# A change to a kernel

A Trainium2 kernel in raw Bass. Each change is traced through the code before it is run; then its result is given, and at the end why.

## The inputs

From the reference program:

~~~python
D_MODEL = 1024
BATCH = 1
SEQ = 1024
DEPTH = 1
HEAD_DIM = 64
N_DIFF_HEADS = 4
DIFF_V_DIM = 2 * HEAD_DIM
N_FOX_HEADS = 8
DIFF_WIDTH = N_DIFF_HEADS * DIFF_V_DIM
FOX_WIDTH = N_FOX_HEADS * HEAD_DIM
MIX_WIDTH = DIFF_WIDTH + FOX_WIDTH
ROT_DIM = HEAD_DIM // 4
ROPE_THETA = 500000.0
Q_BLOCK = 128
DQ_W = N_DIFF_HEADS * 2 * HEAD_DIM
DK_W = N_DIFF_HEADS * 2 * HEAD_DIM
DV_W = DIFF_WIDTH
FQ_W = FOX_WIDTH
FK_W = FOX_WIDTH
FV_W = FOX_WIDTH
FF_W = N_FOX_HEADS
IN_WIDTH = DQ_W + DK_W + DV_W + FQ_W + FK_W + FV_W + FF_W
IN_SPLITS = [DQ_W, DQ_W + DK_W, DQ_W + DK_W + DV_W, DQ_W + DK_W + DV_W + FQ_W,
             DQ_W + DK_W + DV_W + FQ_W + FK_W, DQ_W + DK_W + DV_W + FQ_W + FK_W + FV_W]
N_EXPERTS = 32
TOP_K = 4
D_EXPERT = D_MODEL
SWIGLU_ALPHA = 1.702
SWIGLU_LIMIT = 7.0
MOE_BLOCK = 128
PLE_DIM = 256
NORM_EPS = 1e-5
kernel_name = "hymba_style_diff_fox_moe_block"
_drawn_inputs = setup_inputs
def setup_inputs(seed: int = 0) -> dict:
    key = jax.random.key(seed)
    ks = jax.random.split(key, 24)
    nrm = jax.random.normal
    L, D, E, I = DEPTH, D_MODEL, N_EXPERTS, D_EXPERT
    return {
        "x": nrm(ks[0], (BATCH, SEQ, D), jnp.float32),
        "p": nrm(ks[1], (L, BATCH, SEQ, PLE_DIM), jnp.float32),
        "positions": (jnp.arange(SEQ, dtype=jnp.int32)[None, :]
                      + jax.random.randint(ks[2], (BATCH, 1), 0, 4096, dtype=jnp.int32)),
        "g_attn": 1.0 + 0.02 * nrm(ks[3], (L, D), jnp.float32),
        "w_in": nrm(ks[4], (L, D, IN_WIDTH), jnp.float32) * D ** -0.5,
        "lambda_q1": 0.1 * nrm(ks[5], (L, HEAD_DIM), jnp.float32),
        "lambda_k1": 0.1 * nrm(ks[6], (L, HEAD_DIM), jnp.float32),
        "lambda_q2": 0.1 * nrm(ks[7], (L, HEAD_DIM), jnp.float32),
        "lambda_k2": 0.1 * nrm(ks[8], (L, HEAD_DIM), jnp.float32),
        "g_subln": 1.0 + 0.02 * nrm(ks[9], (L, DIFF_V_DIM), jnp.float32),
        "b_forget": 2.0 + 0.5 * nrm(ks[10], (L, N_FOX_HEADS), jnp.float32),
        "w_out": nrm(ks[11], (L, MIX_WIDTH, D), jnp.float32) * MIX_WIDTH ** -0.5,
        "g_moe": 1.0 + 0.02 * nrm(ks[12], (L, D), jnp.float32),
        "w_router": nrm(ks[13], (L, D, E), jnp.float32) * D ** -0.5,
        "b_router": 0.01 * nrm(ks[14], (L, E), jnp.float32),
        "w_e1": nrm(ks[15], (L, E, D, 2 * I), jnp.float32) * D ** -0.5,
        "b_e1": 0.01 * nrm(ks[16], (L, E, 2 * I), jnp.float32),
        "w_e2": nrm(ks[17], (L, E, I, D), jnp.float32) * I ** -0.5,
        "b_e2": 0.01 * nrm(ks[18], (L, E, D), jnp.float32),
        "g_ple": 1.0 + 0.02 * nrm(ks[19], (L, D), jnp.float32),
        "w_ple_gate": nrm(ks[20], (L, D, D), jnp.float32) * D ** -0.5,
        "w_ple_proj": nrm(ks[21], (L, PLE_DIM, D), jnp.float32) * PLE_DIM ** -0.5,
        "g_final": 1.0 + 0.02 * nrm(ks[22], (D,), jnp.float32),
    }
def setup_inputs(seed=0):
    import zlib
    import numpy as np
    out = dict(_drawn_inputs(seed))
    spreads = {}
    factors = {'lambda_q1': 32.06, 'b_e1': 8.0, 'b_e2': 8.0, 'g_ple': 45.312, 'g_final': 7.969}
    for name, (base, spread) in spreads.items():
        noise = np.random.default_rng([zlib.crc32(name.encode()), seed]).standard_normal(out[name].shape)
        drawn = base * np.exp(spread * noise) if base else spread * noise
        out[name] = __import__('jax').numpy.asarray(drawn.astype(out[name].dtype))
    for name, factor in factors.items():
        out[name] = (out[name] * factor).astype(out[name].dtype)
    return out
~~~

## The kernel

This version passes the check below. Parts that the changes do not touch are left out, as marked.

~~~python
from contextlib import ExitStack
import numpy as np
import concourse.bass as bass
from concourse import mybir
F32 = mybir.dt.float32
F32R = mybir.dt.float32r
I32 = mybir.dt.int32
U32 = mybir.dt.uint32
ALU = mybir.AluOpType
ACT = mybir.ActivationFunctionType
AX = mybir.AxisListType
ds = bass.ds
P = 128
D = 1024
T = 1024
KD = D // P
NT = T // P
# ... lines 18 to 49 left out
def phase_prepare(nc, dram, g, sem):
    with ExitStack() as ctx:
        def sb(name, shape, dt=F32):
            return ctx.enter_context(nc.sbuf_tensor(name, shape, dt))
        def ps(name, shape, dt=F32):
            return ctx.enter_context(nc.psum_tensor(name, shape, dt))
# ... lines 56 to 76 left out
        turned = [ps(f"turned{j}", [P, KD, P]) for j in range(2)]
        z_ps = ps("z_ps", [N_FOX, T])
        xT, ident = g["xT"], g["ident"]
        block = ctx.enter_context(nc.Block())
        @block.sync
        def _(sp):
            sp.dma_start(ident[:, :], dram["c_ident"]).then_inc(sem("a_ident"), 16)
# ... lines 84 to 128 left out
        def _(pe):
            pe.wait_ge(sem("a_ident"), 16)
            with pe.Fori(0, NT // 2) as i:
                for j in range(2):
                    pe.wait_ge(sem("a_xs"), 2 * i + j + 1)
                    pe.wait_ge(sem("a_turned_free"), 2 * i + j + 1)
                    for k in range(KD):
                        ins = nc.tensor.transpose(turned[j][:, k, :], x_scaled[j][:, k * P:(k + 1) * P], ident[:, :])
# ... lines 137 to 139 left out
            for h in range(2):
                for k in range(KD):
                    ins = nc.tensor.matmul(z_ps[:, h * 512:(h + 1) * 512], w_f[:, k, :],
                                           xT[:, k, h * 512:(h + 1) * 512], start=k == 0, stop=k == KD - 1)
            ins.then_inc(sem("a_zps"), 1)
        @block.vector
        def _(dve):
# ... lines 147 to 149 left out
            with dve.Fori(0, NT // 2) as i:
                for j in range(2):
                    dve.wait_ge(sem("a_ssq"), 2 * i + j + 1)
                    nc.vector.tensor_scalar(rstd[:, j:j + 1], ssq[:, j:j + 1], 1.0 / D, EPS, ALU.mult, ALU.add).then_inc(sem("a_mean"), 1)
                for j in range(2):
                    dve.wait_ge(sem("a_rstd"), 2 * i + j + 1)
                    nc.vector.tensor_scalar(x_scaled[j][:, :], x_in[j][:, :], rstd[:, j:j + 1], None,
                                            ALU.mult).then_inc(sem("a_xs"), 1)
                    dve.wait_ge(sem("a_xs"), 2 * i + j + 1)
                    dve.sem_inc(sem("a_x_free"), 1)
                for j in range(2):
                    dve.wait_ge(sem("a_turned"), 2 * i + j + 1)
                    nc.vector.tensor_tensor(xT[:, :, ds((2 * i + j) * P, P)], turned[j][:, :, :],
                                            g_attn[:, :].unsqueeze(2).broadcast_to([P, KD, P]),
                                            ALU.mult).then_inc(sem("a_turned_free"), 1)
            own = Steps(dve, sem("a_dve"))
            dve.wait_ge(sem("a_zps"), 1)
            dve.wait_ge(sem("a_bf"), 16)
            own.step(nc.vector.memset(ones8[:, :], 1.0))
            nc.vector.tensor_scalar(z[:, :], z_ps[:, :], b_f[:, 0:1], None, ALU.add).then_inc(sem("a_z"), 1)
            dve.wait_ge(sem("a_z"), 1)
            nc.vector.scalar_tensor_tensor(z_l[:, :], z[:, :], -1.0, z[:, :], ALU.mult, ALU.min).then_inc(sem("a_z"), 1)
            dve.wait_ge(sem("a_ze"), 1)
            nc.vector.tensor_scalar(z_e[:, :], z_e[:, :], 1.0, None, ALU.add).then_inc(sem("a_z"), 1)
            dve.wait_ge(sem("a_zl"), 1)
            own.step(nc.vector.tensor_scalar(z[:, :], z[:, :], 0.0, None, ALU.min))
            own.step(nc.vector.tensor_tensor(z_l[:, :], z_l[:, :], z[:, :], ALU.subtract))
            nc.vector.tensor_tensor_scan(z_e[:, :], ones8[:, :], z_l[:, :], 0.0, ALU.mult, ALU.add).then_inc(sem("a_negc"), 1)
            dve.wait_ge(sem("a_lam"), 64)
            for n in range(2):
                nc.vector.tensor_tensor_reduce(lam_junk[:, :], lam_in[:, 2 * n, :], lam_in[:, 2 * n + 1, :], 1.0, 0.0,
                                               ALU.mult, ALU.add, lam_s[:, n:n + 1]).then_inc(sem("a_lams"), 1)
                dve.wait_ge(sem("a_lams"), n + 1)
            dve.wait_ge(sem("a_lame"), 1)
            own.step(nc.vector.tensor_tensor(g["neg_lam"][:, :], lam_e[:, 1:2], lam_e[:, 0:1], ALU.subtract))
            own.step(nc.vector.tensor_scalar(g["neg_lam"][:, :], g["neg_lam"][:, :], -LAMBDA_INIT, None, ALU.add))
            dve.wait_ge(sem("a_gain"), 16)
            own.step(nc.vector.tensor_scalar(g["gain"][:, :], g["gain"][:, :], 1.0 - LAMBDA_INIT, None, ALU.mult))
            dve.wait_ge(sem("a_pos"), 16)
            dve.wait_ge(sem("a_inv"), 16)
            own.step(nc.vector.tensor_copy(ang[:, :], pos_i[:, :]))
            own.step(nc.vector.tensor_scalar(ang[:, :], ang[:, :], inv_freq[:, 0:1], None, ALU.mult))
            for n, quarter in enumerate((0.0, 0.25)):
                own.step(nc.vector.tensor_scalar(turns[:, :], ang[:, :], float(1 / (2 * np.pi)), quarter, ALU.mult, ALU.add))
                own.step(nc.vector.tensor_scalar(turns[:, :], turns[:, :], ROUND, None, ALU.add))
                own.step(nc.vector.tensor_scalar(turns[:, :], turns[:, :], ROUND, None, ALU.subtract))
                if n:
                    dve.wait_ge(sem("a_sin"), 1)
                own.step(nc.vector.scalar_tensor_tensor(reduced[:, :], turns[:, :], -TWO_PI_1, ang[:, :], ALU.mult, ALU.add))
                own.step(nc.vector.scalar_tensor_tensor(reduced[:, :], turns[:, :], -TWO_PI_2, reduced[:, :], ALU.mult, ALU.add))
                own.step(nc.vector.scalar_tensor_tensor(reduced[:, :], turns[:, :], -TWO_PI_3, reduced[:, :], ALU.mult, ALU.add))
                own.step(nc.vector.tensor_scalar(reduced[:, :], reduced[:, :], quarter * 2 * np.pi, None, ALU.add))
                nc.vector.tensor_scalar(reduced[:, :], reduced[:, :], PI_BELOW, -PI_BELOW, ALU.min, ALU.max).then_inc(sem("a_red"), 1)
def phase_attention(nc, dram, g, sem, diff):
    tag = "d" if diff else "f"
    q0, k0, v0 = (DQ0, DK0, DV0) if diff else (FQ0, FK0, FV0)
    NH = 4
    with ExitStack() as ctx:
        def sb(name, shape, dt=F32):
            return ctx.enter_context(nc.sbuf_tensor(f"{tag}_{name}", shape, dt))
        def ps(name, shape, dt=F32):
            return ctx.enter_context(nc.psum_tensor(f"{tag}_{name}", shape, dt))
        def s(name):
            return sem(f"{tag}_{name}")
        w_qkv = [sb(f"w_qkv{j}", [P, 3, KD, P]) for j in range(2)]
        q_raw = sb("q_raw", [P, T])
        k_raw = sb("k_raw", [P, T])
        qT = sb("qT", [P, T]) if diff else q_raw
        kT = sb("kT", [P, T]) if diff else k_raw
        v = sb("v", [P, NT, P])
        prob = [[sb(f"prob{b}{m}", [P, T]) for m in range(2)] for b in range(2)]
        probT = [[sb(f"probT{b}{m}", [P, NT, P]) for m in range(1 if diff else 2)] for b in range(2)]
        stat = sb("stat", [P, NT, 2, 5])
        o_row = sb("o_row", [P, NT, P])
        o_sq = sb("o_sq", [P, NT, P])
        o_ss = sb("o_ss", [P, NT])
        if diff:
            zeros = sb("zeros", [P, D])
        if not diff:
            negc = [sb(f"negc{m}", [P, T]) for m in range(2)]
# ... lines 230 to 236 stand in the diff
        wr = dram["w_in"][0].rearrange("(k p) n -> p k n", p=P)
        block = ctx.enter_context(nc.Block())
        @block.sync
        def _(sp):
            with sp.Fori(0, NH // 2) as i:
                for j in range(2):
                    sp.wait_ge(s("w_free"), 2 * i + j + 1)
                    for n, c0 in enumerate((q0, k0, v0)):
                        sp.dma_start(w_qkv[j][:, n, :, :], wr[:, :, ds((2 * i + j) * P + c0, P)]).then_inc(s(f"w{j}"), 16)
                    if diff:
                        share = NPASS * BR // NH
                        sp.wait_ge(s("zeros"), 1)
                        sp.dma_start(dram["y"][ds((2 * i + j) * share, share), :].rearrange("(n p) d -> p n d", p=P),
                                     zeros[:, :].unsqueeze(1).broadcast_to([P, share // P, D])).then_inc(s("cleared"), 16)
                    if not diff:
                        sp.wait_ge(s("negc_free"), 2 * i + j + 1)
                        for m in range(2):
                            sp.dma_start(negc[m][:, :], dram["negc"][ds((2 * i + j) * 2 + m, 1), :].broadcast_to([P, T])
                                         ).then_inc(s("negc"), 16)
            if diff:
                sp.wait_ge(s("cleared"), 16 * NH)
        @block.tensor
        def _(pe):
            pe.sem_inc(s("w_free"), 2)
            with pe.Fori(0, NH // 2) as i:
                for j in range(2):
                    n_head = 2 * i + j
                    pe.wait_ge(s(f"w{j}"), 48 * i + 48)
                    for n in range(2):
                        pe.wait_ge(s("score_free"), (n_head + 1) * 2 * NT)
                        for h in range(2):
                            for k in range(KD):
                                ins = nc.tensor.matmul(score[n][:, h * 512:(h + 1) * 512], w_qkv[j][:, n, k, :],
                                                       xT[:, k, h * 512:(h + 1) * 512], start=k == 0, stop=k == KD - 1)
# ... lines 271 to 293 stand in the diff
                            for m in range(2):
                                if step:
                                    pe.wait_ge(s("score_free"), (n_head + 1) * 2 * NT + 2 * step - 1 + m)
                                for c in range(0, width, 512):
                                    ins = nc.tensor.matmul(score[m][:, c:min(c + 512, width)],
                                                           qT[m * HD:(m + 1) * HD, step * P:(step + 1) * P],
# ... lines 300 to 326 stand in the diff
                        ins = nc.tensor.transpose(turned[:, t, :], o_row[:, t, :], ident[:, :])
                    ins.then_inc(s("o_turned"), 1)
# ... lines 329 to 334 stand in the diff
                    act.wait_ge(s("proj"), 2 * n_head + 1)
# ... lines 336 to 343 stand in the diff
                            for m in range(2):
                                act.wait_ge(s("negmax"), (n_head * NT + step) * 2 + m + 1)
# ... lines 346 to 351 stand in the diff
                                act.wait_ge(s("turned"), (n_head * NT + b) * nm + m + 1)
                                if b >= 2:
                                    act.wait_ge(s("o"), n_head * NT + b - 1)
                                nc.scalar.activation(probT[b % 2][m][:, 0:b + 1, :], turned[:, 0:b + 1, :], ACT.Copy
                                                     ).then_inc(s("probT"), 1)
                                act.wait_ge(s("probT"), (n_head * NT + b) * nm + m + 1)
                                act.sem_inc(s("turned_free"), 1)
                    act.wait_ge(s("o_turned"), n_head + 1)
                    out = mixT[:, ds(n_head + (0 if diff else N_DIFF), 1), :].rearrange("p a t -> p (a t)")
                    nc.scalar.activation(out, turned[:, :, :].rearrange("p a t -> p (a t)"), ACT.Copy,
                                         scale=g["gain"][:, 0:1] if diff else 1.0).then_inc(s("turned_free"), 1)
        @block.gpsimd
        def _(pool):
            if diff:
                nc.gpsimd.memset(zeros[:, :], 0.0).then_inc(s("zeros"), 1)
                with pool.Fori(0, NH // 2) as i:
# ... lines 368 to 374 stand in the diff
            else:
                pool.sem_inc(s("negc_free"), 1)
                with pool.Fori(0, NH // 2) as i:
                    for j in range(2):
                        n_head = 2 * i + j
                        for m in range(2):
                            pool.wait_ge(s("negc"), 32 * n_head + 32)
                            nc.gpsimd.tensor_tensor(negc_d[m][:, :, :], negc[m][:, :].rearrange("p (a t) -> p a t", t=P),
                                                    g["mask"][:, T - P:T].unsqueeze(1).broadcast_to([P, NT, P]),
                                                    ALU.add).then_inc(s("negc_d"), 1)
        @block.vector
        def _(dve):
            dve.sem_inc(s("score_free"), 2 * NT)
            dve.sem_inc(s("o_free"), 2)
            per = DVE_STEPS_DIFF if diff else DVE_STEPS_FOX
            with dve.Fori(0, NH // 2) as i:
                own = Steps(dve, s("dve"), i * per)
                for j in range(2):
                    n_head = 2 * i + j
                    if diff:
                        for n, to in enumerate((qT, kT)):
                            dve.wait_ge(s("rotated"), 2 * n_head + n + 1)
                            own.step(nc.vector.tensor_tensor(prob[0][n][:, :], score[n][:, :], g["sin"][:, :], ALU.mult))
                            dve.wait_ge(s("cos"), 2 * n_head + n + 1)
                            nc.vector.tensor_tensor(to[:, :], to[:, :], prob[0][n][:, :], ALU.add).then_inc(s("roped"), 1)
                    else:
                        dve.wait_ge(s("negc_d"), 2 * n_head + 2)
                    def normalise(b):
                        dve.wait_ge(s("exp"), (n_head * NT + b) * 2 + 2)
                        w = (b + 1) * P
                        own.step(nc.vector.reciprocal(stat[:, b, :, 4:5], stat[:, b, :, 3:4]))
                        own.step(nc.vector.tensor_tensor(stat[:, b, 1, 4:5], stat[:, b, 1, 4:5], g["neg_lam"][:, :], ALU.mult))
                        own.step(nc.vector.tensor_scalar(prob[b % 2][1][:, 0:w], prob[b % 2][1][:, 0:w],
                                                         stat[:, b, 1, 4:5], None, ALU.mult))
                        nc.vector.scalar_tensor_tensor(prob[b % 2][0][:, 0:w], prob[b % 2][0][:, 0:w], stat[:, b, 0, 4:5],
                                                       prob[b % 2][1][:, 0:w], ALU.mult, ALU.add).then_inc(s("prob"), 1)
# ... lines 411 to 421 stand in the diff
                        own.step(ins)
                        dve.sem_inc(s("o_free"), 1)
                    dve.wait_ge(s("turned_free"), n_head * (nm * NT + 1) + 1)
                    for step in range(NT + 2):
                        if diff and 1 <= step <= NT:
                            normalise(step - 1)
                        if step < NT:
                            width = (step + 1) * P
                            for m in range(2):
                                dve.wait_ge(s("score"), (n_head * NT + step) * 2 + m + 1)
                                if step >= 2:
                                    dve.wait_ge(s("turned"), (n_head * NT + step - 2) * nm + min(m, nm - 1) + 1)
                                p = prob[step % 2][m]
                                st = stat[:, step, m, :]
                                settle(dve, s)
                                if diff:
                                    own.step(nc.vector.tensor_tensor_reduce(
                                        p[:, 0:width], score[m][:, 0:width], g["mask"][:, T - width:T], 1.0, 3 * NEG,
                                        ALU.add, ALU.max, st[:, 0:1]))
                                    last = st[:, 0:1]
                                else:
                                    own.step(nc.vector.tensor_tensor_reduce(
                                        p[:, width - P:width], score[m][:, width - P:width], negc_d[m][:, step, :], 1.0, 3 * NEG,
                                        ALU.add, ALU.max, st[:, 0:1]))
                                    last = st[:, 0:1]
                                    if step:
                                        settle(dve, s)
                                        own.step(nc.vector.tensor_tensor_reduce(
                                            p[:, 0:width - P], score[m][:, 0:width - P], negc[m][:, 0:width - P], 1.0, st[:, 0:1],
                                            ALU.add, ALU.max, st[:, 1:2]))
                                        last = st[:, 1:2]
                                dve.sem_inc(s("score_free"), 1)
                                nc.vector.tensor_scalar(st[:, 2:3], last, -1.0, None, ALU.mult).then_inc(s("negmax"), 1)
                        if step >= 2:
                            collect(step - 2)
                    if diff:
                        own.step(nc.vector.tensor_tensor(o_sq[:, :, :], o_row[:, :, :], o_row[:, :, :], ALU.mult))
                        own.step(nc.vector.tensor_reduce(o_ss[:, :], o_sq[:, :, :], AX.X, ALU.add))
                        nc.vector.tensor_scalar(o_ss[:, :], o_ss[:, :], 1.0 / P, EPS, ALU.mult, ALU.add).then_inc(s("mean"), 1)
                        dve.wait_ge(s("rstd"), n_head + 1)
                        nc.vector.tensor_tensor(o_row[:, :, :], o_row[:, :, :],
                                                o_ss[:, :].unsqueeze(2).broadcast_to([P, NT, P]), ALU.mult).then_inc(s("o_row"), 1)
                    else:
                        dve.sem_inc(s("o_row"), 1)
                        dve.sem_inc(s("negc_free"), 1)
                assert own.n == per, own.n
DVE_STEPS_DIFF = 2 * (2 + 3 * NT + 2 * NT + NT + 2)
DVE_STEPS_FOX = 2 * (2 * NT + 2 * (NT - 1) + 3 * NT)
def phase_route(nc, dram, g, sem):
    with ExitStack() as ctx:
        def sb(name, shape, dt=F32):
            return ctx.enter_context(nc.sbuf_tensor(f"c_{name}", shape, dt))
        def ps(name, shape, dt=F32):
            return ctx.enter_context(nc.psum_tensor(f"c_{name}", shape, dt))
        def s(name):
            return sem(f"c_{name}")
        w_out = sb("w_out", [P, KD, D])
        w_r = sb("w_r", [P, KD, E_])
        b_r = sb("b_r", [P, E_])
        g_moe = sb("g_moe", [P, D])
        before = sb("before", [P, P])
        ones = sb("ones", [P, P])
        tokens = sb("tokens", [P, NT], I32)
        zeros = sb("zeros", [P, E_ * T // P], I32)
        experts = sb("experts", [P, E_])
        experts_i = sb("experts_i", [P, E_], I32)
        passes_i = sb("passes_i", [1, NPASS], I32)
        passes = sb("passes", [1, NPASS])
        stage = [sb(f"stage{j}", [P, KD, P]) for j in range(2)]
        x_in = [sb(f"x_in{j}", [P, D]) for j in range(2)]
        h1 = [sb(f"h1{j}", [P, D]) for j in range(2)]
        hn = [sb(f"hn{j}", [P, D]) for j in range(2)]
        hT = [sb(f"hT{j}", [P, KD, P]) for j in range(2)]
        squares = [sb(f"squares{j}", [P, D]) for j in range(2)]
        ssq = sb("ssq", [P, 2])
        rstd = sb("rstd", [P, 2])
        logits = sb("logits", [P, E_])
        top = sb("top", [P, 8])
        top_i = sb("top_i", [P, 8], U32)
        top_f = sb("top_f", [P, 8])
# ... lines 502 to 523 left out
        acc = [ps(f"acc{j}", [P, D]) for j in range(2)]
        turned = ps("turned", [P, KD, P])
        rt_ps = ps("rt_ps", [P, E_])
        pl_ps = ps("pl_ps", [P, E_])
        ident, gates, dense = g["ident"], g["gates"], g["dense"]
# ... lines 529 to 587 left out
        def _(pe):
# ... lines 589 to 605 left out
            def step(i, c):
# ... lines 607 to 611 left out
                for k in range(KD):
                    ins = nc.tensor.transpose(turned[:, k, :], hn[j][:, k * P:(k + 1) * P], ident[:, :])
                ins.then_inc(s("turned"), 1)
                pe.wait_ge(s("turned"), t + 1)
# ... lines 616 to 660 left out
        def _(dve):
# ... lines 662 to 725 left out
            def step(i, c):
                t, j = 2 * i + c, c % 2
                dve.wait_ge(s("turned"), t + 1)
                nc.vector.tensor_copy(hT[j][:, :, :], turned[:, :, :]).then_inc(s("hT"), 1)
# ... lines 730 to 773 left out
def phase_experts(nc, dram, g, sem):
    with ExitStack() as ctx:
        def sb(name, shape, dt=F32):
            return ctx.enter_context(nc.sbuf_tensor(f"e_{name}", shape, dt))
        def ps(name, shape, dt=F32):
            return ctx.enter_context(nc.psum_tensor(f"e_{name}", shape, dt))
        def s(name):
            return sem(f"e_{name}")
        W = 512
        G1, G2 = 2 * FE // W, D // W
        KH = KD // 2
        C = 2 * (G1 + G2)
        AHEAD = 3
        RAW = C // 2
# ... lines 788 to 791 left out
        raw = [sb(f"raw{c}", [P, KH, W]) for c in range(RAW)]
# ... lines 793 to 808 left out
        prod = [ps(f"prod{n}", [P, PB, W]) for n in range(2)]
        act_ps = [ps(f"act_ps{n}", [P, FT, PB, P]) for n in range(2)]
        turned = ps("turned", [P, KD, P])
        ident, table = g["ident"], g["table"]
# ... lines 813 to 825 left out
        def low(eng, vec, who, p, c):
            eng.wait_ge(s("hi"), C * p + c + 1)
            slot, cols = c % (AHEAD + 1), share[who]
            vec.tensor_tensor(lo[slot][:, :, cols], raw[c % RAW][:, :, cols], hi[slot][:, :, cols].bitcast(F32),
                              ALU.subtract).then_inc(s(f"lo_{who}"), 1)
        @block.sync
        def _(sp):
# ... lines 833 to 836 left out
            with sp.Fori(0, NPASS - 1) as p:
                with sp.If(rows_left(sp, p) > 0):
                    e = expert(sp, p)
                    for c in range(C):
# ... lines 841 to 845 left out
                        sp.dma_start(raw[c % RAW][:, :, :],
# ... lines 847 to 881 left out
        def _(pe):
# ... lines 883 to 885 left out
            def turn(n, b):
                pe.wait_ge(s(f"x{b}"), 16 * n + 16)
                pe.wait_ge(s("xT"), PB * n + b + 1)
                for k in range(KD):
                    ins = nc.tensor.transpose(turned[:, k, :], x_rows[:, b, k * P:(k + 1) * P], ident[:, :])
                ins.then_inc(s("x_turned"), 1)
            def turn_act(p, j, blocks):
                pe.wait_ge(s("act_rows"), G1 * p + G1 + j + 1)
                pe.wait_ge(s("act"), G1 * p + G1 + j - 1)
                for b in range(blocks):
                    for i in range(FT):
                        ins = nc.tensor.transpose(act_ps[j % 2][:, i, b, :], act_rows[j % 2][:, b, i * P:(i + 1) * P], ident[:, :])
# ... lines 898 to 932 left out
            for b in range(PB):
                turn(0, b)
            with pe.Fori(0, NPASS - 1) as p:
                rows = rows_left(pe, p)
                def body(blocks):
                    pe.wait_ge(s("xT"), PB * p + PB + 1)
# ... lines 939 to 944 left out
                    turn(p + 1, 0)
# ... lines 946 to 949 left out
                    turn(p + 1, 1)
# ... lines 951 to 958 left out
        def _(act):
            act.sem_inc(s("y_out"), 16)
            def high(p, c):
                act.wait_ge(s(f"w{c}"), 16 * p + 16)
                done(act, p, c - AHEAD - 1)
                nc.scalar.activation(hi[c % (AHEAD + 1)][:, :, :], raw[c % RAW][:, :, :], ACT.Copy).then_inc(s("hi"), 1)
            def high_x(n, b):
                act.wait_ge(s("x_turned"), PB * n + PB + b + 1)
                nc.scalar.activation(xT_hi[:, :, b * P:(b + 1) * P], turned[:, :, :], ACT.Copy).then_inc(s("xT_hi"), 1)
            act.wait_ge(s("b1_whole"), 1)
            nc.scalar.activation(b1[:, :], y[0:2 * E_, :], ACT.Copy).then_inc(s("b1_hi"), 1)
# ... lines 970 to 975 left out
            with act.Fori(0, NPASS - 1) as p:
# ... lines 977 to 982 left out
                def high_act(blocks, j):
                    act.wait_ge(s("act_turned"), G1 * p + G1 + j + 1)
                    nc.scalar.activation(act_hi[:, FT * j:FT * (j + 1), 0:blocks, :], act_ps[j % 2][:, :, 0:blocks, :], ACT.Copy
                                         ).then_inc(s("act_hi"), 1)
                def y_out(blocks, c):
                    done(act, p, 2 * G1 + G2 + c)
                    nc.scalar.activation(y[:, :].rearrange("q (b d) -> q b d", b=PB)[:, 0:blocks, c * W:(c + 1) * W],
                                         prod[c][:, 0:blocks, :], ACT.Copy).then_inc(s("y_free"), 1)
                def body(blocks):
                    nc.scalar.activation(warm[:, :], ident[:, 0:1], ACT.Sigmoid).then_inc(s("warm"), 1)
# ... lines 993 to 1029 left out
        def _(dve):
# ... lines 1031 to 1033 left out
            dve.sem_inc(s("xT"), 1)
            dve.sem_inc(s("turned_free"), 1)
# ... lines 1036 to 1041 left out
            def select(p):
                e = expert(dve, p)
                for part in range(2):
                    nc.vector.tensor_copy(sel[part * E_:(part + 1) * E_, :],
                                          ident[part * E_:(part + 1) * E_, ds(e + part * E_, 1)].broadcast_to([E_, P])
                                          ).then_inc(s("sel"), 1)
            def low_x(n, b):
                cols = slice(b * P, (b + 1) * P)
                dve.wait_ge(s("xT_hi"), PB * n + b + 1)
                nc.vector.tensor_tensor(xT_lo[:, :, cols], turned[:, :, :], xT_hi[:, :, cols].bitcast(F32),
                                        ALU.subtract).then_inc(s("xT"), 1)
# ... lines 1053 to 1109 left out
def phase_finish(nc, dram, g, sem, out):
    with ExitStack() as ctx:
        def sb(name, shape, dt=F32):
            return ctx.enter_context(nc.sbuf_tensor(f"z_{name}", shape, dt))
        def ps(name, shape, dt=F32):
            return ctx.enter_context(nc.psum_tensor(f"z_{name}", shape, dt))
        def s(name):
            return sem(f"z_{name}")
# ... lines 1118 to 1136 left out
        turned = ps("turned", [P, KD, P])
        bias_ps = ps("bias_ps", [P, D])
        gate_ps = ps("gate_ps", [P, D])
        proj_ps = ps("proj_ps", [P, D])
        ident, gates, dense = g["ident"], g["gates"], g["dense"]
# ... lines 1142 to 1199 left out
        def _(pe):
            pe.sem_inc(s("p_free"), 2)
            def turn_dense(i, c):
# ... lines 1203 to 1205 left out
                nc.tensor.transpose(bias_ps[0:E_, 0:P], dense_t[j][:, :], ident[:, :]).then_inc(s("dense_turned"), 1)
# ... lines 1207 to 1213 left out
            def step(i, c):
# ... lines 1215 to 1219 left out
                for k in range(KD):
                    ins = nc.tensor.transpose(turned[:, k, :], hn[j][:, k * P:(k + 1) * P], ident[:, :])
# ... lines 1222 to 1226 left out
                for k in range(KP):
                    ins = nc.tensor.transpose(proj_ps[:, k * P:(k + 1) * P], p_in[j][:, k * P:(k + 1) * P], ident[:, :])
# ... lines 1229 to 1248 left out
        def _(act):
            act.sem_inc(s("sig"), 1)
            def turn_dense(i, c):
                t, j = 2 * i + c, c % 2
                act.wait_ge(s("dense_turned"), t + 1)
                nc.scalar.activation(denseT[j][:, :], bias_ps[0:E_, 0:P], ACT.Copy).then_inc(s("denseT"), 1)
            def turn_p(i, c):
                t, j = 2 * i + c, c % 2
                act.wait_ge(s("p_free"), t + 3)
                nc.scalar.activation(pT[j][:, :, :], proj_ps[:, 0:PLE].rearrange("p (k t) -> p k t", t=P), ACT.Copy
# ... lines 1259 to 1294 left out
        def _(dve):
# ... lines 1296 to 1318 left out
            def turn(i, c):
                t, j = 2 * i + c, c % 2
                dve.wait_ge(s("h_turned"), t + 1)
                nc.vector.tensor_tensor(hT[j][:, :, :], turned[:, :, :], g_ple[:, :].unsqueeze(2).broadcast_to([P, KD, P]),
                                        ALU.mult).then_inc(s("hT"), 1)
# ... lines 1324 to 1336 left out
            def step(i, c):
                turn(i, c)
# ... lines 1339 to 1347 left out
def constants():
    k = np.arange(P)
    ident = np.eye(P, dtype=np.float32)
# ... lines 1351 to 1361 left out
    before = (k[:, None] < k[None, :]).astype(np.float32)
    tokens = (np.arange(NT)[None, :] * P + k[:, None]).astype(np.int32)
    return {"c_ident": ident, "c_mask": mask, "c_inv_freq": inv, "c_rot": rot, "c_before": before,
            "c_tokens": tokens}
def build(nc, dram, out):
# ... lines 1367 to 1369 left out
    with ExitStack() as ctx:
# ... lines 1371 to 1381 left out
        g = {"ident": sb("ident", [P, P]), "minus_half": sb("minus_half", [P, NT]), "gates": sb("gates", [P, NT * TOPK]),
             "dense": sb("dense", [P, NT, E_]), "y_row": sb("y_row", [P, NT * TOPK], I32),
             "table": sb("table", [1, 3 * NPASS + 1], I32)}
        with nc.sbuf_tensor("mixT", [P, KD, T], F32) as mixT:
            g["mixT"] = mixT
            with ExitStack() as inner:
                for name, shape in (("xT", [P, KD, T]), ("mask", [P, T]), ("rot", [P, P]), ("gain", [P, 1]),
# ... lines 1389 to 1424 left out
~~~

## The check

Each version is built for the chip and then run in the instruction-level simulator with its race detector on. The run must end, and the outputs must be finite and agree with the reference within bounds. A version can fail by a data race, a semaphore race, a deadlock, NaN or inf, wrong values, a read of memory that it has not written, or a refusal by the build. The simulator fills memory that was never written with NaN and refuses most reads of bytes that still belong to an earlier tile.

## Change 1, to the kernel above

~~~diff
--- before.py
+++ after.py
@@ -230,7 +230,8 @@
             negc_d = [sb(f"negc_d{m}", [P, NT, P]) for m in range(2)]
         score = [ps(f"score{m}", [P, T]) for m in range(2)]
         turned = ps("turned", [P, NT, P])
-        o_ps = [ps(f"o_ps{b}", [P, P]) for b in range(2)]
+        o_ps = [ps(f"o_ps{b}", [P, 2, P]) for b in range(2)]
+        per_raw = 3 if diff else 2
         xT, mixT, ident = g["xT"], g["mixT"], g["ident"]
         nm = 1 if diff else 2
         wv = P // nm
@@ -271,23 +272,42 @@
                         ins.then_inc(s("proj"), 1)
                     if diff:
                         for n, raw in enumerate((q_raw, k_raw)):
-                            pe.wait_ge(s("raw"), 3 * n_head + n + 1)
+                            pe.wait_ge(s("raw"), per_raw * n_head + n + 1)
                             for h in range(2):
                                 ins = nc.tensor.matmul(score[n][:, h * 512:(h + 1) * 512], g["rot"][:, :],
                                                        raw[:, h * 512:(h + 1) * 512], start=True, stop=True)
                             ins.then_inc(s("rotated"), 1)
-                    pe.wait_ge(s("turned_free"), n_head * (nm * NT + 1) + 1)
-                    for t in range(NT):
+                    def project_v(t):
+                        pe.wait_ge(s("v_copied"), n_head * NT + t + 1)
                         for k in range(KD):
-                            ins = nc.tensor.matmul(turned[:, t, :], xT[:, k, t * P:(t + 1) * P], w_qkv[j][:, 2, k, :],
+                            ins = nc.tensor.matmul(o_ps[t % 2][:, 1, :], xT[:, k, t * P:(t + 1) * P], w_qkv[j][:, 2, k, :],
                                                    start=k == 0, stop=k == KD - 1)
-                    ins.then_inc(s("v"), 1)
-                    pe.wait_ge(s("v"), n_head + 1)
-                    pe.sem_inc(s("w_free"), 1)
+                        ins.then_inc(s("v"), 1)
+                        if t == NT - 1:
+                            pe.wait_ge(s("v"), n_head * NT + NT)
+                            pe.sem_inc(s("w_free"), 1)
                     if diff:
+                        pe.wait_ge(s("turned_free"), n_head * (nm * NT + 1) + 1)
+                        for t in range(NT):
+                            for k in range(KD):
+                                ins = nc.tensor.matmul(turned[:, t, :], xT[:, k, t * P:(t + 1) * P], w_qkv[j][:, 2, k, :],
+                                                       start=k == 0, stop=k == KD - 1)
+                        ins.then_inc(s("v"), 1)
+                        pe.wait_ge(s("v"), n_head + 1)
+                        pe.sem_inc(s("w_free"), 1)
                         pe.wait_ge(s("roped"), 2 * n_head + 2)
                     else:
-                        pe.wait_ge(s("raw"), 3 * n_head + 2)
+                        for t in range(2):
+                            project_v(t)
+                        pe.wait_ge(s("raw"), per_raw * n_head + 2)
+                    def turn(b, m):
+                        pe.wait_ge(s("prob"), (n_head * NT + b) * nm + m + 1)
+                        pe.wait_ge(s("turned_free"), n_head * (nm * NT + 1) + b * nm + m + 1)
+                        if diff and b == 0:
+                            pe.wait_ge(s("raw"), per_raw * n_head + 3)
+                        for kb in range(b + 1):
+                            ins = nc.tensor.transpose(turned[:, kb, :], prob[b % 2][m][:, kb * P:(kb + 1) * P], ident[:, :])
+                        ins.then_inc(s("turned"), 1)
                     for step in range(NT + 2):
                         if step < NT:
                             width = (step + 1) * P
@@ -300,27 +320,26 @@
                                                            kT[m * HD:(m + 1) * HD, c:min(c + 512, width)],
                                                            start=True, stop=True)
                                 ins.then_inc(s("score"), 1)
+                        if not diff and step < NT // 2 - 1:
+                            for t in range(2):
+                                project_v(2 * step + 2 + t)
+                        if 1 <= step <= NT:
+                            turn(step - 1, 0)
                         if step >= 2:
                             b = step - 2
                             pe.wait_ge(s("o_free"), n_head * NT + b + 1)
-                            if b == 0:
-                                pe.wait_ge(s("raw"), 3 * n_head + 3)
+                            if diff and b == 0:
+                                pe.wait_ge(s("raw"), per_raw * n_head + 3)
+                            if not diff:
+                                pe.wait_ge(s("v_copied"), n_head * NT + b + 3)
                             for m in range(nm):
                                 pe.wait_ge(s("probT"), (n_head * NT + b) * nm + m + 1)
                                 for kb in range(b + 1):
-                                    ins = nc.tensor.matmul(o_ps[b % 2][:, m * wv:(m + 1) * wv], probT[b % 2][m][:, kb, :],
+                                    ins = nc.tensor.matmul(o_ps[b % 2][:, 0, m * wv:(m + 1) * wv], probT[b % 2][m][:, kb, :],
                                                            v[:, kb, m * wv:(m + 1) * wv], start=kb == 0, stop=kb == b)
                             ins.then_inc(s("o"), 1)
-                        if 1 <= step <= NT:
-                            b = step - 1
-                            for m in range(nm):
-                                pe.wait_ge(s("prob"), (n_head * NT + b) * nm + m + 1)
-                                pe.wait_ge(s("turned_free"), n_head * (nm * NT + 1) + b * nm + m + 1)
-                                if b == 0 and m == 0:
-                                    pe.wait_ge(s("raw"), 3 * n_head + 3)
-                                for kb in range(b + 1):
-                                    ins = nc.tensor.transpose(turned[:, kb, :], prob[b % 2][m][:, kb * P:(kb + 1) * P], ident[:, :])
-                                ins.then_inc(s("turned"), 1)
+                        if not diff and 1 <= step <= NT:
+                            turn(step - 1, 1)
                     pe.wait_ge(s("o_row"), n_head + 1)
                     pe.wait_ge(s("turned_free"), n_head * (nm * NT + 1) + nm * NT + 1)
                     for t in range(NT):
@@ -329,6 +348,8 @@
         @block.scalar
         def _(act):
             act.sem_inc(s("turned_free"), 1)
+            if not diff:
+                act.sem_inc(s("v_copied"), 2)
             with act.Fori(0, NH // 2) as i:
                 for j in range(2):
                     n_head = 2 * i + j
@@ -336,8 +357,15 @@
                     nc.scalar.activation(q_raw[:, :], score[0][:, :], ACT.Copy, scale=SCALE).then_inc(s("raw"), 1)
                     act.wait_ge(s("proj"), 2 * n_head + 2)
                     nc.scalar.activation(k_raw[:, :], score[1][:, :], ACT.Copy).then_inc(s("raw"), 1)
-                    act.wait_ge(s("v"), n_head + 1)
-                    nc.scalar.activation(v[:, :, :], turned[:, :, :], ACT.Copy).then_inc(s("raw"), 1)
+                    def copy_v(t):
+                        act.wait_ge(s("v"), n_head * NT + t + 1)
+                        nc.scalar.activation(v[:, t, :], o_ps[t % 2][:, 1, :], ACT.Copy).then_inc(s("v_copied"), 1)
+                    if diff:
+                        act.wait_ge(s("v"), n_head + 1)
+                        nc.scalar.activation(v[:, :, :], turned[:, :, :], ACT.Copy).then_inc(s("raw"), 1)
+                    else:
+                        for t in range(2):
+                            copy_v(t)
                     for step in range(NT + 1):
                         if step < NT:
                             width = (step + 1) * P
@@ -346,6 +374,9 @@
                                 nc.scalar.activation(prob[step % 2][m][:, 0:width], prob[step % 2][m][:, 0:width], ACT.Exp,
                                                      bias=stat[:, step, m, 2:3], accum_out=stat[:, step, m, 3:4]
                                                      ).then_inc(s("exp") if diff else s("prob"), 1)
+                        if not diff and step < NT // 2 - 1:
+                            for t in range(2):
+                                copy_v(2 * step + 2 + t)
                         if step >= 1:
                             b = step - 1
                             for m in range(nm):
@@ -368,7 +399,7 @@
                     for j in range(2):
                         n_head = 2 * i + j
                         for n, (raw, to) in enumerate(((q_raw, qT), (k_raw, kT))):
-                            pool.wait_ge(s("raw"), 3 * n_head + n + 1)
+                            pool.wait_ge(s("raw"), per_raw * n_head + n + 1)
                             nc.gpsimd.tensor_tensor(to[:, :], raw[:, :], g["cos"][:, :], ALU.mult).then_inc(s("cos"), 1)
                         pool.wait_ge(s("mean"), n_head + 1)
                         nc.gpsimd.tensor_tensor(o_ss[:, :], o_ss[:, :], g["minus_half"][:, :], ALU.pow).then_inc(s("rstd"), 1)
@@ -411,11 +442,11 @@
                     def collect(b):
                         dve.wait_ge(s("o"), n_head * NT + b + 1)
                         if diff:
-                            ins = nc.vector.tensor_copy(o_row[:, b, :], o_ps[b % 2][:, :])
+                            ins = nc.vector.tensor_copy(o_row[:, b, :], o_ps[b % 2][:, 0, :])
                         else:
                             own.step(nc.vector.reciprocal(stat[:, b, :, 4:5], stat[:, b, :, 3:4]))
                             for m in range(2):
-                                ins = nc.vector.tensor_scalar(o_row[:, b, m * wv:(m + 1) * wv], o_ps[b % 2][:, m * wv:(m + 1) * wv],
+                                ins = nc.vector.tensor_scalar(o_row[:, b, m * wv:(m + 1) * wv], o_ps[b % 2][:, 0, m * wv:(m + 1) * wv],
                                                               stat[:, b, m, 4:5], None, ALU.mult)
                                 if m == 0:
                                     own.step(ins)
~~~

### Trace

1. Hunks in order.
   - `o_ps` grows from `[P, P]` to `[P, 2, P]`: half 0 holds the attention output, half 1 a V projection. `per_raw` is 3 (diff) or 2 (fox).
   - PE gains `project_v(t)`, writing `o_ps[t % 2][:, 1, :]`, with semaphores `v_copied` and `v`. Diff keeps the old projection into `turned`. `turn(b, m)` is factored out.
   - In PE's step loop, fox calls `project_v(2 * step + 2 + t)` at steps 0 to 2. `turn(step-1, 0)` moves ahead of the output matmuls, and `turn(step-1, 1)` stays behind them for fox.
   - ACT seeds `v_copied` with 2 and gains `copy_v(t)`, reading half 1 into `v[:, t, :]`.
   - Pool's `raw` wait uses `per_raw`. DVE's `collect` indexes half 0.

2. Space and legality. One `o_ps` tile is 2 * 128 * 4 = 1024 bytes per partition, within one 2 KiB bank. `score` takes 2 * 4 KiB and `turned` 4 KiB, leaving 4 KiB, so two tiles fit even at a whole bank each. A matmul output of 128 columns stays in one bank, ACT may read PSUM, and `v[:, t, :]` is SBUF. Nothing here is refused.

3. Do the `raw` counts still fit? Fox ACT now increments `raw` twice per head (q, k). PE waits `2 * n_head + 2`: head 0 waits for 2, head 3 for 8, and 8 have been posted by then. Diff keeps 3 increments and waits 3h+1, 3h+2, 3h+3. The third is inside `turn` at b = 0, and again under `diff and b == 0`. The counts match.

4. `v` and `v_copied`. `project_v(t)` waits `v_copied >= 8h + t + 1`. With the seed of 2 that means 8h + t - 1 copies: t = 0 and 1 of head 0 pass on the seed, t = 2 needs copy 0, t = 7 needs copy 5. ACT's `copy_v(t)` waits `v >= 8h + t + 1`, and each projection posts one. PE alone increments `v` and ACT alone increments `v_copied`. `project_v(7)` waits `v >= 8h + 8` before freeing the weights. No overwrite of half 1 before its own copy, and no ambiguous wait.

5. Is `v` written before it is read? Output block b reads `v[:, 0..b]` and waits `v_copied >= 8h + b + 3`, meaning copies 0 to b are done. Block 0 wants 3 and block 7 wants 10, which is all eight copies plus the seed. Could the next head's copies overwrite `v` early? Copy 0 of head h+1 follows a projection that PE issues after the previous head's output matmuls. The Trainium skill's TensorE page states that matmuls complete in program order, so that write is ordered.

6. Deadlock in the new fox order. PE step s: scores(s), two projections (s < 3), turn(s-1, 0), output(s-2), turn(s-1, 1). ACT step s: exp(s) twice, two copies, probT(s-1, 0) and (s-1, 1).
   - Step 0: scores and projections 2 and 3 need copies 0 and 1, which ACT made before its loop.
   - Step 1: projections 4 and 5 need copies 2 and 3, made in ACT step 0 after exp(0). That exp needs only scores(0) and DVE.
   - Step 4: turn(3, 0) waits prob(3) and `turned_free` 17h + 7, i.e. probT(2, 1). ACT's probT(2) waits `o >= 8h + 1`, given by output(0) in PE step 2.
   - Step 9: turn is skipped as 9 > NT. Output(7) waits probT(7), from ACT step 8.

   DVE's reduction at step s waits for both turns of s-2, issued in PE step s-1. No cycle appears.

7. The same for diff: turn(b) now precedes output(b-1). It waits prob(b), from `normalise(b)` at the start of DVE step b+1, whose exp(b) came from an earlier step. It also waits `turned_free` 9h + b + 1, i.e. probT(b-1), which needs output(b-3) from PE step b-1. Satisfiable.

8. Does `turned` lose a guard in fox? The removed wait `n_head * (nm * NT + 1) + 1` reappears in `turn(0, 0)` as 17h + 1, with 17 increments per head, so the previous mixT copy is finished before overwrite. Weight reuse still follows all eight projections.

9. `o_ps` across heads: could `project_v(0)` write a bank that `collect` of the old head still reads? PE waits `o_row >= h + 1` at the end of each head. DVE posts that after `own.step(ins)` of every `collect`. That wait keeps old-head DVE reads apart from new-head writes.

10. Within a head, can accumulation groups disturb each other? `start` clears the bits of the whole bank, so half 0 and half 1 share a zero region. `project_v` runs its eight matmuls to `stop` before any other group begins. The two `m` output groups are also sequential. No partial sum is open when another `start` lands, so values survive.

11. Bank sharing between engines. Half 0 and half 1 of one `o_ps` tile now lie in one bank. Is PE's output write to `o_ps[b % 2][:, 0, :]` ordered against ACT's `copy_v` read of `o_ps[t % 2][:, 1, :]`? Take b = 0 in PE step 2.
    - PE: scores(2), project_v(6) (needs copy 4), project_v(7) (needs copy 5), turn(1, 0), then output(0) into `o_ps[0]`.
    - Output(0) waits: `o_free` 8h + 1; `v_copied` 8h + 3, only copy 0; `probT` for block 0, issued in ACT step 1.
    - ACT step 2: exp(2, 0), exp(2, 1), then copy_v(6) reading `o_ps[0][:, 1, :]`, then copy_v(7), then probT(1).

    Copy 6 comes after probT(0) on ACT, so waiting for probT(0) says nothing about it. turn(1, 0) waits prob(1) and probT(0), again earlier. Nothing makes output(0) wait for copy 6. If exp(2) is late, copy 6 reads the bank while PE writes its other half.

12. Is that a fault, given disjoint bytes? The Trainium skill's PSUM page says TensorE writing and ScalarE reading one bank and quadrant at once raise a collision even at disjoint columns, and that the guard must be by bank. Both accesses cover all 128 partitions, so no quadrant separates them.

13. Remaining pairs. Output(1) in PE step 3 waits probT(1), which ACT issues after copies 6 and 7 on its FIFO queue; that closes it and all later blocks. `collect(0)` on DVE waits only `o` for block 0, so its read of `o_ps[0]` is likewise unordered with copy 6. Earlier copies are done before output(0), since probT(0) follows copies 4 and 5.

14. Weighing. Counts, dataflow, accumulation and deadlock close. One pair remains in each fox head: output(0) against copy_v(6) in the bank of `o_ps[0]`, with `collect(0)` behind it. Bytes are disjoint, so values would probably be right if the collision went unreported; that leaves a real chance of passing. The forecast is a PSUM bank conflict in the fox attention phase.

Verdict before the run: it fails with a data race (chance of passing: 36 in 100).

### Result

The version failed with a data race.

~~~text
PsumBankConflict: PSUM bank conflict (core 0): PE WRITE(f_o_ps0) and the earlier Activation READ(f_o_ps0) both use PSUM bank 6, partitions 0-31, and nothing orders them: the earlier instruction is Activation instruction #142 and engine PE is only synchronized with Activation instructions through #139.
Prior Instruction I-3538 : ACT Activation wait:S[f_v]>=R[Activation_tmp_3535] out=[dt.float32@f_v_set+768:[[1024, 128], [1, 128]]] in=[dt.float32@f_o_ps0_set+128:[[256, 128], [1, 128]], 0, 1, 0] func=ActivationFunctionType.Copy  update:S[f_v_copied]++1
Current Instruction I-2617 :  PE Matmult wait:S[f_probT]>=R[PE_tmp_2556] out=[dt.float32@f_o_ps0_set:[[256, 128], [1, 64]]] in=[dt.float32@f_v_set:[[1024, 128], [1, 64]], dt.float32@f_probT00_set:[[1024, 128], [1, 128]]] start_tensor_calc=True stop_tensor_calc=True tile_size=(128, 128) tile_position=(0, 0) 
~~~

## Trying a fix

Step 11 found it: the PE write to `f_o_ps0` is output(0), waiting on `f_probT`; Activation #142, reading `f_o_ps0_set+128` into `f_v_set+768`, is copy_v(6). PE is synchronized only through #139. Step 13's `collect(0)` is the same slip.

~~~diff
--- before.py
+++ after.py
@@ -332,5 +332,5 @@
                                 pe.wait_ge(s("raw"), per_raw * n_head + 3)
                             if not diff:
-                                pe.wait_ge(s("v_copied"), n_head * NT + b + 3)
+                                pe.wait_ge(s("v_copied"), n_head * NT + NT + 2)
                             for m in range(nm):
                                 pe.wait_ge(s("probT"), (n_head * NT + b) * nm + m + 1)
~~~

The seed of 2 plus eight copies per head makes 8h + 10, so every output waits for copies 6 and 7, and `collect` inherits that order through `o`. ACT reaches them after exp(2), which needs only scores(2), the turns of block 0 and the DVE reductions before `collect(0)`, so no cycle forms. No space changes. The remaining risk is a second fault hidden by this early stop; a pass is likely. Chance of passing: 90 in 100.

The patched version passed the check.

The run confirms that the race is gone and that the fox order ends with values within bounds; the patched version was not run on a chip. The patch cures the fault. It gives up the overlap of output(0) with copies 6 and 7, one copy more than needed: 8h + 9 covers copy 6. "every output" holds for fox only.

## Why change 1 failed

The rule is that PSUM is guarded by bank and quadrant, not by address: the Trainium skill's PSUM page says that PE writing while ScalarE reads one bank and quadrant collides even at disjoint columns. Before change 1, V went to `turned`, so no V copy read an `o_ps` bank, and `o_free` held PE behind `collect`. A chip would be harmed if the two overlap (not run).

The trace in hindsight. The forecast before the first run was right. Steps 11 and 12 decided it: "Nothing makes output(0) wait for copy 6", in one bank.

Step 14 is false for a chip: "values would probably be right if the collision went unreported". The PSUM page says colliding readers mostly get wrong data, disjoint columns included, and near the edge of the overlap even with no error raised.

Step 13's second pair, `collect(0)` against `copy_v(6)`, is ordered in the patched version, where `o` for block 0 follows all eight copies. Step 9 leans on `Steps`, whose body is left out. The result settles that the checker counts disjoint halves of a bank as a conflict. The failing version itself was not run to the end; the patched version, with the same order of work and a longer wait, did end.

To carry over. When a change puts a second producer's data beside an existing PSUM tile in the same bank, check that any two accesses by different engines to one bank and quadrant are ordered one way or the other, reads against reads included, and not merely those that touch the same bytes.
